# A change to a kernel

A Trainium2 kernel in raw Bass. Each change is traced through the code before it is run; then its result is given, and at the end why.

## The inputs

From the reference program:

~~~python
D_MODEL = 1024
BATCH = 1
SEQ = 256
DEPTH = 2
N_A = DEPTH // 2
N_B = DEPTH - N_A
CONV_W = 3
N_HEADS = 8
HEAD_DIM = D_MODEL // N_HEADS
BLOCK = 256
TOPK = 3
Q_CHUNK = 32
ROT_DIM = HEAD_DIM // 4
ROPE_THETA = 500000.0
MEM_LEN = 256
MEM_HEADS = 4
MEM_HEAD_DIM = D_MODEL // MEM_HEADS
D_FF = ((8 * D_MODEL + 3 * 256 - 1) // (3 * 256)) * 256
EPS = 1e-6
DEPTH_2 = 1
DN_HEADS = 8
DN_HEAD_DIM = 128
DN_WIDTH = DN_HEADS * DN_HEAD_DIM
CONV_K = 5
CHUNK = 64
MLA_HEADS = 8
Q_LORA = 512
KV_LORA = 256
NOPE_DIM = 128
ROPE_DIM = 64
V_DIM = 128
QK_DIM = NOPE_DIM + ROPE_DIM
MLA_WIDTH = MLA_HEADS * V_DIM
ROPE_THETA_2 = 10000.0
Q_BLOCK = 128
N_EXPERTS = 16
CAPACITY_FACTOR = 2
D_EXPERT = 1024
N_BRANCHES = 2
N_MOD = 6
IN_SPLITS = (3 * DN_WIDTH,
             DN_WIDTH,
             2 * DN_HEADS,
             2 * DN_HEADS,
             Q_LORA,
             KV_LORA,
             ROPE_DIM,
             N_BRANCHES * D_MODEL)
N_IN = sum(IN_SPLITS)
def setup_inputs(seed=0):
    out = dict(first_inputs(seed))
    for name, value in second_inputs(seed + 1).items():
        if name != "x":
            out[name + "_2"] = value
    return out
def setup_inputs(seed=0):
    import zlib
    import numpy as np
    out = dict(_drawn_inputs(seed))
    spreads = {}
    factors = {'norm_mem': 8.0,
     'norm_memkv': 8.0,
     'norm_ffn': 3.278,
     'norm_final': 2.714,
     'kv_norm': 8.0,
     'b_mod_2': 4.165,
     'g_mix_2': 5.612,
     'a_log_2': 2.745,
     'dn_o_gain_2': 8.0,
     'q_gain_2': 8.0,
     'w_uq_2': 3.131,
     'kv_gain_2': 8.0,
     'g_ffn_2': 5.005}
    for name, (base, spread) in spreads.items():
        noise = np.random.default_rng([zlib.crc32(name.encode()), seed]).standard_normal(out[name].shape)
        drawn = base * np.exp(spread * noise) if base else spread * noise
        out[name] = __import__('jax').numpy.asarray(drawn.astype(out[name].dtype))
    for name, factor in factors.items():
        out[name] = (out[name] * factor).astype(out[name].dtype)
    return out
~~~

## The kernel

This version passes the check below. Parts that the changes do not touch are left out, as marked.

~~~python
import math
import concourse.bass as bass
import numpy as np
from concourse import mybir
ALU = mybir.AluOpType
ACT = mybir.ActivationFunctionType
F32 = mybir.dt.float32
F32R = mybir.dt.float32r
I32 = mybir.dt.int32
AX_X = mybir.AxisListType.X
P = 128
EPS = 1e-6
# ... lines 13 to 16 left out
BANK = 512
SEQ = 256
D = 1024
KT = D // P
TT = SEQ // P
D_FF = 2816
FT = D_FF // P
ROT = 32
# ... lines 25 to 31 left out
N_EXP = 16
CAP = 2 * SEQ // N_EXP
# ... lines 34 to 38 left out
class Queue:
# ... lines 40 to 42 left out
    def do(self, fn, *after):
        self.n += 1
        def run(e):
            for sem, value in after:
                e.wait_ge(sem, value)
            fn(e).then_inc(self.sem, 1)
        self.ops.append(run)
        return (self.sem, self.n)
    def raw(self, fn):
        self.ops.append(fn)
# ... lines 53 to 59 left out
    def link_but_one(self, ins, last=False):
# ... lines 61 to 64 left out
def build(nc, A, out):
    sbuf_at = {}
    top = [0]
    def place(name, shape, dt, offset=None):
        size = 4 * int(np.prod(shape[1:]))
        if offset is None:
            offset = top[0]
            top[0] += (size + 31) // 32 * 32
        sbuf_at[name] = offset
        return nc.alloc_sbuf_tensor_at(name, list(shape), dt, offset=BASE + offset)
    BASE = (nc.sbuf_base + 63) // 64 * 64
    S = {n: nc.alloc_semaphore(n) for n in (
# ... lines 77 to 79 left out
    raw_in = [nc.alloc_semaphore(f"raw_in{s}") for s in range(RING)]
# ... lines 81 to 85 left out
    bank = [nc.alloc_psum_tensor(f"bank{b}", [P, BANK], F32) for b in range(8)]
    G = bank[:4]
    X = bank[4:]
    raw = [place(f"w_raw{s}", [P, CHUNK_W], F32) for s in range(RING)]
    whi = [place(f"w_hi{s}", [P, CHUNK_W], F32R) for s in range(RING)]
    wlo = [place(f"w_lo{s}", [P, CHUNK_W], F32R, offset=sbuf_at[f"w_raw{s}"]) for s in range(RING)]
    side = [place(f"w_mod{s}", [P, 2, D], F32) for s in range(RING)]
    ident = place("ident", [P, P], F32)
# ... lines 94 to 96 left out
    neg_half = place("neg_half", [P, 4], F32)
# ... lines 98 to 100 left out
    rope1 = place("rope1", [ROT, 2, SEQ], F32)
# ... lines 102 to 105 left out
    xn = place("xn", [P, TT, D], F32)
# ... lines 107 to 115 left out
        bank = 0
# ... lines 117 to 120 left out
        return (S["act_evac"], st.evac_a)
    def dve_evacs():
        return (S["dve_evac"], st.evac_v)
    bank_free = [[] for _ in range(4)]
    def finish(rows_done):
        stored = nc.alloc_semaphore("stored")
# ... lines 127 to 133 stand in the diff
            e.wait_ge(stored, 16 * TT)
        sp.raw(store)
        with nc.Block() as block:
            for engine, queue in ((block.tensor, pe), (block.scalar, act), (block.vector, dve),
                                  (block.gpsimd, pool), (block.sync, sp)):
                def run(e, queue=queue):
                    for op in queue.ops:
                        op(e)
                engine(run)
# ... lines 143 to 155 left out
        (dst, src), = parts
# ... lines 157 to 161 left out
    def load_chunks(n, source, base, beside=None):
        def run(e):
            def one(c, u):
                slot = (base + u) % RING
                m = base + c
                e.wait_ge(S["chunk_used"], m + 1)
                for dst, src in halves(source(c, raw[slot])):
                    e.dma_start(dst, src).then_inc(raw_in[slot], 16)
                if beside and c in beside:
                    beside[c](e)
            if beside:
                for c in range(n):
                    one(c, c % RING)
            else:
                loop(e, n, one)
        sp.raw(run)
    def hi_split(e, m, slot):
# ... lines 179 to 181 left out
        e.activation(whi[slot][:, 0:w], raw[slot][:, 0:w], ACT.Copy).then_inc(S["hi_ready"], 1)
# ... lines 183 to 191 left out
    def gemm(n, source, pe_chunk, act_chunk=None, dve_chunk=None, ready=(), act_ready=(),
# ... lines 193 to 200 left out
        st.bank = (b0 + n) % RING
        by_dve = dve_chunk is not None and banks_of != "act"
        evac, e0 = (S["dve_evac"], ev) if by_dve else (S["act_evac"], ea)
        free = [list(bank_free[(b0 + c) % RING]) for c in range(RING)]
        for c in range(max(0, n - RING), n):
            bank_free[(b0 + c) % RING] = [(evac, e0 + c + 1)]
# ... lines 207 to 231 left out
        def runner(split, chunk, waits, sem, evbase, links, chain):
            def run(e):
                def one(c, u):
                    splits(e, c, u, split)
                    if chunk is not None:
                        if isinstance(c, int) and c == 0:
                            for s_, v_ in waits:
                                e.wait_ge(s_, v_)
                        e.wait_ge(S["chunk_used"], RING + base + c + 1)
                        ch = Chain(e, chain[0], chain[1] + c * links)
                        chunk(e, c, (u + b0) % RING, ch).then_inc(sem, 1)
                        assert ch.k == links, (ch.k, links)
                if chunk is not None and n >= 2 * RING:
                    for s_, v_ in waits:
                        e.wait_ge(s_, v_)
                loop(e, n, one)
            return run
# ... lines 249 to 259 left out
    def chunk_in_parts(source, parts, bk=None, act_chunk=None, dve_chunk=None, act_ready=(), dve_ready=(), dve_links=0, by_dve=False):
        base, ea, ev, slot = st.n, st.evac_a, st.evac_v, st.n % RING
        bk = st.bank if bk is None else bk
# ... lines 263 to 266 left out
        st.bank = (bk + 1) % RING
        free = list(bank_free[bk])
        bank_free[bk] = [(S["dve_evac"], ev + 1) if by_dve else (S["act_evac"], ea + 1)]
# ... lines 270 to 314 left out
    def fm_chunk(bh, bl, width=256, kts=KT):
        def chunk(e, c, u, slot):
            for f in range(width // P):
                dst = G[u][:, f * SEQ:(f + 1) * SEQ]
                for k in range(kts):
                    if f == 0:
                        wait_tile(e, k)
                    lo, hi_ = k * width + f * P, k * width + (f + 1) * P
                    e.matmul(dst, whi[slot][:, lo:hi_], bh[:, k, :], start=(k == 0), stop=False)
                    e.matmul(dst, whi[slot][:, lo:hi_], bl[:, k, :], start=False, stop=False)
                    ins = e.matmul(dst, wlo[slot][:, lo:hi_], bh[:, k, :], start=False,
                                   stop=(k == kts - 1))
            return ins
        return chunk
    def tm_chunk(bh, bl, width=256, kts=KT):
        def chunk(e, c, u, slot):
            for t in range(TT):
                dst = G[u][:, t * width:(t + 1) * width]
                for k in range(kts):
                    if t == 0:
                        wait_tile(e, k)
                    xs = slice(t * P, (t + 1) * P)
                    w0, w1 = whi[slot][:, k * width:(k + 1) * width], wlo[slot][:, k * width:(k + 1) * width]
                    e.matmul(dst, bh[:, k, xs], w0, start=(k == 0), stop=False)
                    e.matmul(dst, bh[:, k, xs], w1, start=False, stop=False)
                    ins = e.matmul(dst, bl[:, k, xs], w0, start=False, stop=(k == kts - 1))
            return ins
# ... lines 342 to 366 left out
    def copy_tm(dst, width=256, first=0):
# ... lines 368 to 370 left out
    def add_tm(dst, width=256):
        def chunk(e, c, u, ch):
            d = dst[:, :, bass.ds(c * width, width)]
            return e.tensor_tensor(d, d, G[u][:, :].rearrange("p (t n) -> p t n", t=TT), ALU.add)
# ... lines 375 to 379 left out
    for n_, k_ in VROWS:
# ... lines 381 to 387 left out
    misc = nc.alloc_semaphore("vectors_in")
    mix_in = nc.alloc_semaphore("first_gain_in")
    x_in = nc.alloc_semaphore("x_in")
    pos_in = nc.alloc_semaphore("positions_in")
# ... lines 392 to 399 left out
    def load_vectors(e):
        for n_, k_ in VROWS[1:]:
# ... lines 402 to 410 left out
        for j, nm in enumerate(("positions", "positions_2")):
            e.dma_start(pos_i[:, j, :], A[nm].broadcast_to((ROPE_2, SEQ))).then_inc(pos_in, 16)
    MISC = (misc, 16 * (len(VROWS) + 4))
    t_ones = pool.do(lambda e: e.memset(ones[:, :], 1.0))
    t_nh = pool.do(lambda e: e.memset(neg_half[:, :], -0.5))
# ... lines 416 to 422 left out
    for sw, n_ in ((swap1, ROT), (swap2, ROPE_2)):
# ... lines 424 to 430 left out
    for n_ in range(4):
        dve.raw(lambda e, n_=n_: e.memset(small[:, 164 + n_:165 + n_], 0.0).then_inc(S["chunk_used"], 1))
    act.do(lambda e: e.activation(small[:, 160:161], neg_half[:, 0:1], ACT.Square), t_nh)
    for n_ in range(4):
        dve.raw(lambda e, n_=n_: e.memset(small[:, 179 + n_:180 + n_], 0.0).then_inc(S["act_evac"], 1))
        dve.raw(lambda e, n_=n_: e.memset(small[:, 168 + n_:169 + n_], 0.0).then_inc(S["dve_evac"], 1))
        dve.raw(lambda e, n_=n_: e.memset(small[:, 172 + n_:173 + n_], 0.0).then_inc(S["lo_ready"], 1))
# ... lines 438 to 441 left out
    def rstd_rows(src, ready, width, half=None, by_act=False):
# ... lines 443 to 448 left out
        b_ = act.do(lambda e: e.activation(xn[:, 1, 0:width], src[:, 1, :], ACT.Square,
                                           accum_out=ss[:, 1:2]), *(half or ready))
# ... lines 451 to 479 left out
    def split_features(toks, gain, bias, free, also=(), into=None, behind=None, whole=None):
# ... lines 481 to 513 left out
    def norm_to_features(src, ready, gain, bias, free, vector=None, whole=None):
# ... lines 515 to 518 left out
        return split_features(turn_rows(xn, rows), gain, bias, free, whole=whole)
    def attention(heads, kts, scale, score, v, pbuf, ptbuf, ready, causal=None, free=(), vector=None, beside=None):
# ... lines 521 to 530 left out
        def softmax(h, ts):
# ... lines 532 to 546 left out
            for t_ in range(TT):
                te = act.do(lambda e, t_=t_: e.activation(
                    p3[:, t_, :], src[:, t_, :], ACT.Exp, bias=nb[:, t_:t_ + 1], scale=scale,
                    accum_out=den[:, t_:t_ + 1]), t, *wfree)
# ... lines 551 to 633 left out
    mod_used = nc.alloc_semaphore("mod_used")
    side_in = [nc.alloc_semaphore(f"mod_in{s}") for s in range(RING)]
# ... lines 636 to 639 left out
        n_ = MOD_ORDER.index(v_)
# ... lines 641 to 647 left out
        n_ = MOD_ORDER.index(v_)
        free = list(bank_free[3]) + [t_cw] if j == 0 else []
# ... lines 650 to 668 left out
    mem_in = nc.alloc_semaphore("mem_in")
# ... lines 670 to 672 left out
    for t_ in range(TT):
# ... lines 674 to 714 left out
    for j, dst in enumerate((bpair[:, 0:8], bpair[:, 8:16], xgain)):
        dve.do(lambda e, j=j, dst=dst: e.tensor_copy(dst.rearrange("p (c h) -> p c h", h=2), by_pair[:, j, :, :]))
# ... lines 717 to 751 left out
    for j, (tab, n_) in enumerate(((rope1, ROT), (rope2, ROPE_2))):
# ... lines 753 to 774 left out
    def ffn(l, prepare=None, between=None, after_bank=None):
# ... lines 776 to 781 left out
        ta = act_evacs()
# ... lines 783 to 801 left out
        for b in DOWN_BANKS:
            t_, hf = b // 2, b % 2
# ... lines 804 to 812 left out
    down_bank = nc.alloc_semaphore("down_bank")
    down_n = {"n": 0}
    def down(n, source, beside, held):
        n0 = down_n["n"]
        down_n["n"] += 4
        free = [list(w) for w in bank_free]
        all_gated = dve_evacs()
        def chunk(e, c, u, slot):
            if c == 1:
                e.wait_ge(*all_gated)
            last = c == n - 1
            for kb in ([(kk, b) for b in DOWN_BANKS for kk in range(2)] if last else
                       [(kk, b) for kk in range(2) for b in DOWN_BANKS]):
                kk, b = kb
                if c == 0 and kk == 0:
                    for w in free[b]:
                        e.wait_ge(*w)
                k = 2 * c + kk
                for t_ in (b // 2,):
                    for hf in (b % 2,):
                        dst = G[2 * t_ + hf][:, :]
                        w0 = whi[slot][:, kk * D + hf * BANK:kk * D + (hf + 1) * BANK]
                        w1 = wlo[slot][:, kk * D + hf * BANK:kk * D + (hf + 1) * BANK]
                        xh, xl = a_hi[:, k, t_ * P:(t_ + 1) * P], a_lo[:, k, t_ * P:(t_ + 1) * P]
                        e.matmul(dst, xh, w0, start=(k == 0), stop=False)
                        e.matmul(dst, xh, w1, start=False, stop=False)
                        ins = e.matmul(dst, xl, w0, start=False, stop=(k == 2 * n - 1))
                if last and kk == 1 and b != DOWN_BANKS[-1]:
                    ins.then_inc(down_bank, 1)
            return ins
# ... lines 843 to 846 left out
    def gemm_straight(n, source, chunk, beside, held=0):
        base = st.n
        load_chunks(n, source, base, beside)
        def run_pe(e):
            for c in range(n):
                e.wait_ge(S["hi_ready"], base + c + 1)
                e.wait_ge(S["lo_ready"], RING + base + c + 1)
                chunk(e, c, c % RING, (base + c) % RING).then_inc(S["chunk_used"], 1)
        pe.raw(run_pe)
        def ahead(split, n):
            def run(e):
                loop(e, n, lambda c, u: split(e, base + c + AHEAD, (base + u + AHEAD) % RING))
# ... lines 859 to 882 left out
    tx, tx1, _ = ffn(0)
# ... lines 884 to 910 left out
    gt = place("gt", [P, 2, D], F32, offset=F0)
# ... lines 912 to 918 left out
    gt_in, gfin_in = nc.alloc_semaphore("gt_in"), nc.alloc_semaphore("gfin_in")
    def load_late(e):
        for w in mem_done:
            e.wait_ge(*w)
        for j, v_ in enumerate((2, 5)):
            e.dma_start(gtb[:, j, :], A["b_mod_2"][:, v_ * D:(v_ + 1) * D].broadcast_to((P, D))).then_inc(gt_in, 16)
        e.dma_start(gfin[:, :], A["norm_final"].rearrange("(a d) -> a d", a=1).broadcast_to((P, D))).then_inc(gfin_in, 16)
        for j, nm in enumerate(("a_log_2", "dt_bias_2")):
            e.dma_start(dtb[:, j, :], A[nm].rearrange("a b c -> a (b c)").broadcast_to((P, 16))).then_inc(gfin_in, 16)
    act.raw(load_late)
    def modulation_prepare():
        after = [all_used(), dve_evacs()]
# ... lines 931 to 999 left out
    dve.raw(lambda e, m=st.n + AHEAD - 1: lo_split(e, m, m % RING))
    for t_ in range(TT):
# ... lines 1002 to 1052 left out
    conv_silu = nc.alloc_semaphore("conv_silu")
    class Conv:
# ... lines 1055 to 1067 left out
        def chunk(self, c, in_parts=False):
            if c == 0:
                for b in range(2):
                    for o_ in (0, SEQ + 2):
                        self.tz = dve.do(lambda e, b=b, o_=o_: e.memset(pad[:, b, :, o_:o_ + 2], 0.0), *self.free)
            self.padded[c] = (S["act_evac"], st.evac_a + 1)
            self.turned[c] = (S["dve_evac"], st.evac_v + 1)
            if c:
                Conv.silus += 1
                self.silu[c - 1] = (conv_silu, Conv.silus)
            def act_pad(e, c_, u, ch):
                if c:
                    self.silu_of(e, c - 1)
                if c >= 2:
                    e.wait_ge(*self.turned[c - 2])
                return e.activation(pad[:, c % 2, :, 2:2 + SEQ], G[u][:, :].rearrange("p (k t) -> p k t", k=2), ACT.Copy)
            def dve_conv(e, c_, u, ch):
                e.wait_ge(*self.padded[c])
                if c >= 2:
                    e.wait_ge(*self.silu[c - 2])
                for w in range(CONV2):
                    for f in range(2):
                        k = (c // 2) * 8 + self.h0 + (c % 2) * 2 + f
                        y = cy[:, c % 2, f, :]
                        src = pad[:, c % 2, f, w:w + SEQ]
                        ins = (e.tensor_scalar(y, src, w5col(w, k), None, ALU.mult) if w == 0 else
                               e.scalar_tensor_tensor(out=y, in0=src, scalar=w5col(w, k), in1=y, op0=ALU.mult, op1=ALU.add))
                        if (w, f) != (CONV2 - 1, 1):
                            ch.link_but_one(ins, last=(w == CONV2 - 1))
                return ins
            if in_parts:
                return chunk_in_parts(self.source(c), [fm_part(h_hi, h_lo, f) for f in range(2)], act_chunk=act_pad,
                                      dve_chunk=dve_conv, dve_links=9, dve_ready=[self.tz])
            gemm(1, self.source(c), fm_chunk(h_hi, h_lo), act_chunk=act_pad, dve_chunk=dve_conv, dve_links=9, banks_of="act",
                 act_ready=[self.tz, *self.free] if c == 0 else [], dve_ready=[self.tz])
# ... lines 1103 to 1113 left out
        dst = slot[:, 0:KT * 96].rearrange("p (k n) -> p k n", k=KT)
# ... lines 1115 to 1121 left out
        for t_ in range(TT):
# ... lines 1123 to 1135 left out
    for j, (k0, k1) in enumerate(((0, 4), (4, 6))):
# ... lines 1137 to 1143 left out
        for k in range(k0, k1):
            g_ = col("q_gain_2", k) if j == 0 else col("kv_gain_2", k - 4)
# ... lines 1146 to 1182 left out
        for t_ in range(TT):
# ... lines 1184 to 1216 left out
        cs = slice(64 * b, 64 * b + 64)
        pool.do(lambda e, b=b, cs=cs: e.memset(blk[cs, cs], 1.0), t)
        pool.do(lambda e, b=b, cs=cs: e.memset(hal[cs, b, :], 1.0), t)
        t2 = pool.do(lambda e, b=b, cs=cs: e.memset(tri[cs, :, cs], 1.0), t)
        pool.do(lambda e, cs=cs: e.affine_select(out=id64[cs, :], in_=id64[cs, :], compare_op=ALU.not_equal,
                                                 fill=1.0, base=0, pattern=[[-1, CH]], channel_multiplier=1), t2)
        pool.do(lambda e, cs=cs: e.affine_select(out=tri[cs, 0, cs], in_=tri[cs, 0, cs], compare_op=ALU.is_ge,
                                                 fill=0.0, base=0, pattern=[[1, CH]], channel_multiplier=-1), t2)
        pool.do(lambda e, cs=cs: e.affine_select(out=tri[cs, 1, cs], in_=tri[cs, 1, cs], compare_op=ALU.is_ge,
                                                 fill=0.0, base=0, pattern=[[-1, CH]], channel_multiplier=1), t2)
# ... lines 1227 to 1273 left out
        bk = G[st.bank]
        w = [t1, t_masks, *bank_free[st.bank]]
        for t_ in range(TT):
# ... lines 1277 to 1288 left out
        bank_free[st.bank] = [t2, t3]
# ... lines 1290 to 1294 left out
        for kind, g_ in enumerate((be, eg)):
# ... lines 1296 to 1309 left out
    class Group:
# ... lines 1311 to 1389 left out
        def masks(self, bk, bfree, *free):
# ... lines 1391 to 1393 left out
            for n_, other in enumerate((kf, qf)):
                w = [self.t_unit, *bfree[n_]]
                for t_ in range(TT):
                    for h in range(4):
                        for b in range(2):
                            cs = slice(t_ * P + 64 * b, t_ * P + 64 * b + 64)
                            o_ = t_ * 256 + h * 64
# ... lines 1401 to 1408 left out
            for t_ in range(TT):
# ... lines 1410 to 1415 left out
                t_T = dve.do(lambda e, t_=t_: e.tensor_tensor(f4(Tm, t_), idb, f4(Tm, t_), ALU.subtract), t2)
# ... lines 1417 to 1427 left out
        def inverse(self, bk, bfree, turn_bank, hooks, scaled_free, *free):
# ... lines 1429 to 1470 left out
            def scaled_keys(turned, t_):
                from_, store, b, tp = turned[t_]
# ... lines 1473 to 1480 left out
            def scaled_values(turned, t_):
                from_, store, b, tp = turned[t_]
# ... lines 1483 to 1513 left out
        def recur(self, bk, bfree, *free):
# ... lines 1515 to 1519 left out
            t_s, t_out, t_k, t_o = [t_T], [t_T, *free], None, None
            t_in = [t for b in range(3) for t in bfree[b]]
            o_done = []
            for step in range(4):
                way = [(d_, *place_of(d_, step)) for d_ in range(2)]
                dst = early[:, step, :, :] if step < 2 else o_late[step - 2][:, :, :]
                if step:
# ... lines 1527 to 1538 left out
                    if step < 3:
                        for d_, t_, b, cs, tok_ in way:
                            for h in range(4):
                                g_ = t_ * 16 + d_ * 8 + h0 + h
                                t_dec = act.do(lambda e, d_=d_, h=h, b=b, g_=g_: e.activation(
                                    Sst[:, d_ * 4 + h, :], Sst[:, d_ * 4 + h, :], ACT.Copy, scale=glb[:, b, g_:g_ + 1]), tk, tq)
                    t_k = dve.do(lambda e, step=step: e.tensor_tensor(rr[:, :, :], w3(0), bc4(steps[:, 0, step, h0:h0 + 4]), ALU.mult),
                                 tk, t_T, gate_t["steps"], *free)
                    t_r = dve.do(lambda e, step=step: e.tensor_tensor(rr[:, :, :], vb[:, step, :, :], rr[:, :, :], ALU.subtract), t_k, t_vb)
                    t_o = dve.do(lambda e, dst=dst, step=step: e.tensor_tensor(dst, w3(1), bc4(steps[:, 1, step, h0:h0 + 4]), ALU.mult),
# ... lines 1549 to 1553 left out
                for h in range(4):
                    for d_, t_, b, cs, tok_ in way:
                        r_ = rr[cs, h, :] if step else vb[cs, 0, h, :]
                        tv = pe.do(lambda e, h=h, cs=cs, d_=d_, t_=t_, r_=r_: e.matmul(
# ... lines 1558 to 1603 left out
    def z_part(c, bk=None, pieces=2):
# ... lines 1605 to 1623 left out
        for _ in z_part(0):
# ... lines 1625 to 1631 left out
    def sig_tm(dst, func, first=0):
# ... lines 1633 to 1642 left out
    def mla_out(c):
        def chunk(e, c_, u, ch):
            cs = slice(c * 256, (c + 1) * 256)
            return e.tensor_tensor(merged[:, :, cs], G[u][:, :].rearrange("p (t n) -> p t n", t=TT), gat[:, :, cs], ALU.mult)
# ... lines 1647 to 1665 left out
    for _ in first_side:
# ... lines 1667 to 1670 left out
        st.bank = (b + 1) % RING
# ... lines 1672 to 1695 left out
        free = [group[0].t_T, group[0].t_vb, group[0].t_ks]
# ... lines 1697 to 1723 left out
    class OutNorm:
# ... lines 1725 to 1737 left out
        def lengths(self, by_act):
            sq_ = osq[self.grp]
            t = dve.do(lambda e: e.tensor_reduce(self.r0.rearrange("p (t h) -> p t h", t=TT), sq_[:, :, :, :], AX_X, ALU.add), self.t)
            t = dve.do(lambda e: e.tensor_scalar(self.r0, self.r0, 1.0 / P, EPS, ALU.mult, ALU.add), t)
# ... lines 1742 to 1744 left out
            else:
                self.tr = pool.do(lambda e: e.tensor_tensor(self.r1, self.r0, neg_half[:, 0:1].broadcast_to((P, 8)), ALU.pow),
                                  t, t_nh, pool_last())
        def scaled(self):
            rv = self.r1.rearrange("p (t h a) -> p t h a", t=TT, a=1)
            self.ts = {}
            for c in range(2):
                hs = slice(2 * c, 2 * c + 2)
                for t_ in range(TT):
                    self.ts[c] = dve.do(lambda e, hs=hs, t_=t_: e.tensor_tensor(
                        self.o[:, t_, hs, :], self.o[:, t_, hs, :], rv[:, t_, hs, :].broadcast_to((P, 2, P)), ALU.mult), self.tr, self.tz)
        def features(self, j, bk, *free):
            for kk in range(2):
                for t_ in range(TT):
                    tp = pe.do(lambda e, kk=kk, t_=t_: e.transpose(
                        bk[:, kk * SEQ + t_ * P:kk * SEQ + (t_ + 1) * P],
                        self.o[:, t_, 2 * j + kk, :], ident[:, :]), self.ts[j], *free)
# ... lines 1762 to 1766 left out
            th = act.do(lambda e: e.activation(hi, x3, ACT.Copy, scale=gain), tp)
# ... lines 1768 to 1772 left out
    def first_norm():
# ... lines 1774 to 1782 left out
        for j in range(2):
            b = st.bank
            st.bank = (b + 1) % RING
            bank_free[b] = [onorm[0].features(j, G[b], *bank_free[b])]
# ... lines 1787 to 1791 left out
    t_o = group[1].done
    onorm[1].squares(*t_o)
# ... lines 1794 to 1798 left out
    def dn_part(e, dst, slot, ks):
        for t in range(TT):
            xs = slice(t * P, (t + 1) * P)
# ... lines 1802 to 1819 left out
    dn_free = [list(bank_free[(st.bank + c) % RING]) for c in range(2)]
# ... lines 1821 to 1825 left out
    def merge(c):
        def chunk(e, c_, u, ch):
            if c:
                e.wait_ge(S["dve_evac"], ev_m + c)
            cs = slice(c * 256, (c + 1) * 256)
            ch.link(e.tensor_tensor(mt[:, c % 2, :, :], G[u][:, :].rearrange("p (t n) -> p t n", t=TT), ga[:, :, cs], ALU.mult))
            return e.tensor_tensor(merged[:, :, cs], merged[:, :, cs], mt[:, c % 2, :, :], ALU.add)
        return chunk
    def turn_columns(src, c, bk, *w):
        for kk in range(2):
            for t_ in range(TT):
                tp = pe.do(lambda e, kk=kk, t_=t_: e.transpose(
                    bk[:, kk * SEQ + t_ * P:kk * SEQ + (t_ + 1) * P],
                    src[:, t_, (2 * c + kk) * P:(2 * c + kk + 1) * P], ident[:, :]), *w)
# ... lines 1840 to 1842 left out
    def merged_features(c, t_in):
        tp = turn_columns(merged, c, X[c], t_in, xfree[c])
        x3 = X[c][:, :].rearrange("p (k t) -> p k t", k=2)
        dsl = slice(2 * c, 2 * c + 2)
        th = act.do(lambda e: e.activation(h_hi[:, dsl, :], x3, ACT.Copy), tp)
# ... lines 1848 to 1860 left out
    E, C = N_EXP, CAP
    NSLOT = 18
    first = st.n + 4
    ring_at = [sbuf_at[f"{n_}{(first + i) % RING}"] for i in range(RING) for n_ in ("w_raw", "w_hi")]
    wexp = [place(f"w_exp{i}", [P, 2, D], F32, offset=at)
            for i, at in enumerate((F0 + 24576, F0 + 32768, A0 + 16384, A0 + 24576, A0 + 32768, S0, S0 + 24576,
                                    S0 + 8192, S0 + 16384, *ring_at, XN))]
    e_in = [nc.alloc_semaphore(f"expert_in{s_}") for s_ in range(NSLOT)]
    def order():
        for x_ in range(E):
            for j in range(4):
                yield "w_gate_2", x_, j
            for j in range(4):
                yield "w_up_2", x_, j
            if x_:
                for j in range(4):
                    yield "w_down_2", x_ - 1, j
        for j in range(4):
            yield "w_down_2", E - 1, j
    def load_expert(e, n_):
        name, x_, j = list(order())[n_]
        e.dma_start(wexp[n_ % NSLOT][:, :, :],
                    A[name][0][x_][256 * j:256 * j + 256, :].rearrange("(p k) n -> p k n", k=2)).then_inc(e_in[n_ % NSLOT], 16)
# ... lines 1884 to 1886 left out
    rw_in = nc.alloc_semaphore("router_in")
    def early_experts(e):
        for w in t_o:
            e.wait_ge(*w)
        e.dma_start(rw[:, :, :], A["w_router_2"][0].rearrange("(k p) n -> p k n", p=P)).then_inc(rw_in, 16)
        for n_ in range(3):
            load_expert(e, n_)
    sp.raw(early_experts)
    def next_experts(c):
        def run(e):
            if c == 2:
                e.wait_ge(*t_gated)
            for n_ in ((3, 4), (5,), (6,))[c]:
                load_expert(e, n_)
        return {0: run} if c < 3 else None
    cE, m8, sm, iot = small[:, 64:80], small[0:E, 80:88], small[:, 88:96].rearrange("p (a t) -> p a t", a=4), small[:, 96:128]
    by_k = lambda v_: mcol[:, v_, :].rearrange("p (k a) -> p k a", a=1).broadcast_to((P, KT, E))
    xr = place("xr", [P, KT, SEQ], F32, offset=A0)
    jx = place("jx", [P, TT, D], F32, offset=A0 + 8192)
    cur = place("cur", [E, 2, SEQ], F32, offset=A0 + 40960)
    mk_ = place("mk_", [E, SEQ], F32, offset=A0 + 43008)
    zr = place("zr", [E, SEQ], F32, offset=A0 + 44032)
    t_z0r = pool.do(lambda e: e.memset(zr[:, :], 0.0), *t_o, pool_last())
    t_i = pool.do(lambda e: e.iota(iot, pattern=[[1, C]], base=1, channel_multiplier=0,
                                   allow_small_or_imprecise_dtypes=True), t_z0r)
    t = pool.do(lambda e: e.tensor_tensor(rwg[:, :, :], rw[:, :, :], by_k(2), ALU.mult), (rw_in, 16), *t_o, t_i)
    t_b = dve.do(lambda e: e.tensor_reduce(aff[:, 0, 0, :], rwg[:, :, :].rearrange("p k n -> p n k"), AX_X, ALU.add), t)
    t_rw = pool.do(lambda e: e.tensor_tensor(rwg[:, :, :], rw[:, :, :], by_k(3), ALU.mult), t_b)
    tp = pe.do(lambda e: e.matmul(X[0][:, 0:E], ones[:, :], aff[:, 0, 0, :], start=True, stop=True), t_b, xfree[0])
    t_cE = dve.do(lambda e: e.tensor_copy(cE, X[0][:, 0:E]), tp)
    xfree[0] = t_cE
    act.do(lambda e: e.activation(small[:, 177:178], neg_half[:, 0:1], ACT.Exp))
    def residual(c):
        def chunk(e, c_, u, ch):
            if c:
                e.wait_ge(S["dve_evac"], ev_r + c)
            cs = slice(c * 256, (c + 1) * 256)
            ch.link(e.tensor_tensor(mt[:, c % 2, :, :], G[u][:, :].rearrange("p (t n) -> p t n", t=TT),
                                    gt[:, 0:1, cs].broadcast_to((P, TT, 256)), ALU.mult))
            return e.tensor_tensor(x[:, :, cs], x[:, :, cs], mt[:, c % 2, :, :], ALU.add)
        return chunk
# ... lines 1928 to 1930 left out
    def row_squares(c, t_in):
        for t_ in range(TT):
            cs = slice(c * 256, (c + 1) * 256)
            if c < 3:
                t_sq.append(act.do(lambda e, t_=t_: e.activation(jx[:, t_, cs], x[:, t_, cs], ACT.Square,
                                                                 accum_out=ssq[:, t_, c:c + 1]), t_in, t_merged))
            else:
                t_sq.append(dve.do(lambda e, t_=t_: e.tensor_tensor_reduce(
                    out=jx[:, t_, cs], in0=x[:, t_, cs], in1=x[:, t_, cs], scale=1.0, scalar=0.0,
                    op0=ALU.mult, op1=ALU.add, accum_out=ssq[:, t_, c:c + 1]), t_in, t_merged))
    def raw_features(c, t_in):
        b = c % 2
# ... lines 1943 to 1948 stand in the diff
                tok = pe.do(lambda e, t_=t_, k=k: e.matmul(
                    X[2 + t_][:, 0:E], xr[:, k, t_ * P:(t_ + 1) * P], rwg[:, k, :],
                    start=(k == 0), stop=(k == KT - 1)), t_xr[c], t_rw, xfree[2 + t_])
        return tok
    for c in range(4):
        gemm(1, cols(A["w_out_2"][0], first=c * 256), tm_chunk(h_hi, h_lo), dve_chunk=residual(c), dve_links=1,
# ... lines 1955 to 1957 left out
            raw_features(c - 1, (S["dve_evac"], ev_r + c))
        if c > 1:
            router_part(c - 2)
    t_x1 = dve_evacs()
    row_squares(3, t_x1)
# ... lines 1963 to 1968 stand in the diff
    t_rs = pool.do(lambda e: e.tensor_tensor(rs, rq, neg_half[:, 0:2], ALU.pow), t, t_nh, pool_last())
    xeT = place("xeT", [P, KT, E * C], F32, offset=F0 + 8192)
    ye = place("ye", [P, E // 4, D], F32, offset=sbuf_at["h_hi"])
    Sa = place("Sa", [P, TT, E * C], F32R, offset=A0)
    SG = place("SG", [P, TT, E * C], F32, offset=A0 + 4096)
    GT = place("GT", [P, E // 4, SEQ], F32, offset=A0 + 8192)
    sg = [place(f"sg{j}", [P, KT * C], F32, offset=A0 + 12288 + 1024 * j) for j in range(2)]
    hx = [place(f"hx{j}", [P, KT * C], F32, offset=A0 + 14336 + 1024 * j) for j in range(2)]
    hT = [place(f"hT{j}", [P, 2, P], F32, offset=F0 + 41024 + 1024 * j) for j in range(2)]
    cap_free = [all_used(), t_x1]
    x_hi, x_lo = (buf[:, :, :].rearrange("p k t -> p (k t)").rearrange("p (t d) -> p t d", t=TT) for buf in (h_hi, h_lo))
    def rows_hi(t_):
        act.do(lambda e: e.activation(x_hi[:, t_, :], x[:, t_, :], ACT.Copy, scale=rs[:, t_:t_ + 1]), t_rs, all_used())
    def rows_lo(t_):
        tn = act.do(lambda e: e.activation(xn[:, t_, :], x[:, t_, :], ACT.Copy, scale=rs[:, t_:t_ + 1]), t_rs)
        return pool.do(lambda e: e.tensor_tensor(x_lo[:, t_, :], xn[:, t_, :], x_hi[:, t_, :].bitcast(F32), ALU.subtract), tn)
    rows_hi(0)
    t_rows = {}
    l3 = lambda t_: X[2 + t_][:, 0:E]
    col3 = lambda v_: v_.rearrange("p (t a) -> p t a", a=1).broadcast_to((P, TT, E))
    a0, a1 = aff[:, 0, :, :], aff[:, 1, :, :]
    for t_ in range(TT):
# ... lines 1991 to 1996 left out
    t_rows[0] = rows_lo(0)
    rows_hi(1)
    t_rows[1] = rows_lo(1)
    t = dve.do(lambda e: e.tensor_reduce(sm[:, 1, :], a0, AX_X, ALU.add), t)
    t = dve.do(lambda e: e.reciprocal(sm[:, 2, :], sm[:, 1, :]), t)
# ... lines 2002 to 2007 stand in the diff
        a_, b_ = r_ % 2, (r_ + 1) % 2
        t = dve.do(lambda e, a_=a_: e.max(m8, cur[:, a_, :]), t)
        t = dve.do(lambda e, a_=a_, b_=b_: e.match_replace(cur[:, b_, :], m8, cur[:, a_, :], -1.0), t)
    ps = cur[:, 1, :]
    t = dve.do(lambda e: e.tensor_scalar(mk_[:, :], cur[:, 0, :], 0.0, None, ALU.is_lt), t)
    t = dve.do(lambda e: e.tensor_tensor_scan(ps, mk_[:, :], zr[:, :], 0.0, ALU.add, ALU.add), t, t_z0r)
# ... lines 2014 to 2019 stand in the diff
    t_S = {}
    for t_ in range(TT):
        t_S[t_] = dve.do(lambda e, t_=t_: e.tensor_tensor(
            e4(Sa, t_), iot.rearrange("p (a c) -> p a c", a=1).broadcast_to((P, E, C)),
            a1[:, t_, :].rearrange("p (e a) -> p e a", a=1).broadcast_to((P, E, C)), ALU.is_equal), t, t_i, *cap_free)
# ... lines 2025 to 2031 stand in the diff
            tp = pe.do(lambda e, b=b, k=k, t_=t_, part=part, n_=n_: e.matmul(
                G[b][:, :], part[:, t_, (k // 2) * 256:(k // 2 + 1) * 256].rearrange("p (q h) -> p h q", h=2)[:, k % 2, :], Sa[:, t_, :],
                start=(n_ == 0), stop=(n_ == 3)), t_S[t_], t_rows[t_], *bank_free[b])
# ... lines 2035 to 2048 stand in the diff
        for n_ in range(7, NCH):
            if n_ == 7:
                e.wait_ge(*t_merged)
            elif 9 <= n_ < 17:
                e.wait_ge(S["chunk_used"], RING + first - 4 + (n_ - 9) // 2 + 1)
            elif n_ == 17:
                e.wait_ge(*t_rows[1])
            elif n_ >= NSLOT:
# ... lines 2057 to 2090 stand in the diff
                e.wait_ge(e_hT, x_)
            else:
                e.wait_ge(e_gates, 2)
            for c in range(2):
# ... lines 2095 to 2100 stand in the diff
                    ins = e.transpose((XD, XT)[g_ // 2][:, o_:o_ + P], SG[:, t_, g_ * P:(g_ + 1) * P], ident[:, :])
            ins.then_inc(e_gates, 1)
        def residual_in():
            for t_ in range(TT):
# ... lines 2105 to 2113 stand in the diff
            gate_up(x_)
            if x_ == 0:
                turn_gates()
            else:
                down(x_ - 1)
            turn_hidden(x_)
# ... lines 2120 to 2123 left out
        down(E - 1)
        group_out(E // 4 - 1)
    pe.raw(pe_experts)
    gf2 = place("gf2b", [P, D], F32, offset=A0)
    g2_in = nc.alloc_semaphore("g_final_in")
    def load_g2(e):
        for w in done_before:
            e.wait_ge(*w)
        e.dma_start(gf2[:, :], A["g_final_2"].rearrange("(a d) -> a d", a=1).broadcast_to((P, D))).then_inc(g2_in, 16)
    act.raw(load_g2)
    def act_experts(e):
        for w in done_before:
            e.wait_ge(*w)
        def silu(x_):
            e.wait_ge(*used("w_up_2", x_, 3))
            if x_ >= 2:
                e.wait_ge(e_hid, x_ - 1)
            e.activation(sg[x_ % 2][:, :], XG[x_ % 2][:, 0:W4], ACT.Silu).then_inc(e_silu, 1)
        def hidden_T(x_):
            e.wait_ge(e_turned, x_ + 1)
            if x_ >= 2:
                e.wait_ge(*used("w_down_2", x_ - 2, 3))
            e.activation(hT[x_ % 2][:, :, :], XT[:, 0:W4].rearrange("p (c q) -> p c q", c=2), ACT.Copy).then_inc(e_hT, 1)
        for x_ in range(E):
            silu(x_)
            if x_ == 0:
                e.wait_ge(e_gates, 1)
                for b in range(2):
                    ins = e.activation(GT[:, 2 * b:2 * b + 2, :], (XD, XT)[b][:, :].rearrange("p (g t) -> p g t", g=2), ACT.Copy)
                ins.then_inc(e_gates, 1)
            hidden_T(x_)
    act.raw(act_experts)
    def dve_experts(e):
        for w in done_before:
            e.wait_ge(*w)
        def hidden(x_):
            e.wait_ge(e_silu, x_ + 1)
            if x_ >= 2:
                e.wait_ge(e_turned, x_ - 1)
# ... lines 2163 to 2172 stand in the diff
                y(x_ - 1)
        y(E - 1)
# ... lines 2175 to 2199 stand in the diff
    f1 = np.float32(THETA_1) ** (-np.arange(0, ROT, 2, dtype=np.float32) / np.float32(ROT))
    f2 = np.float32(THETA_2) ** (-np.arange(ROPE_2 // 2, dtype=np.float32) / np.float32(ROPE_2 // 2))
    inv[:, 0] = np.tile(f1, 4)
    inv[:, 1] = np.tile(f2, 2)
    return {"inv_freq": inv}
def kernel(**inputs):
# ... lines 2206 to 2217 left out
~~~

## The check

Each version is built for the chip and then run in the instruction-level simulator with its race detector on. The run must end, and the outputs must be finite and agree with the reference within bounds. A version can fail by a data race, a semaphore race, a deadlock, NaN or inf, wrong values, a read of memory that it has not written, or a refusal by the build. The simulator fills memory that was never written with NaN and refuses most reads of bytes that still belong to an earlier tile.

## Change 1, to the kernel above

~~~diff
--- before.py
+++ after.py
@@ -127,7 +127,8 @@
         waits = [all_used(), dve_evacs(), act_evacs(), (S["pool_done"], pool.n)]
         def store(e):
             for t_ in range(TT):
-                e.wait_ge(*rows_done[t_])
+                for w in rows_done[t_]:
+                    e.wait_ge(*w)
                 e.dma_start(out[0][t_ * P:(t_ + 1) * P, :], x[:, t_, :]).then_inc(stored, 16)
             for w in waits:
                 e.wait_ge(*w)
@@ -1943,6 +1944,19 @@
         tp = turn_columns(x, c, X[b], t_in, xfree[b])
         t_xr[c] = xfree[b] = act.do(lambda e: e.activation(
             xr[:, 2 * c:2 * c + 2, :], X[b][:, :].rearrange("p (k t) -> p k t", k=2), ACT.Copy), tp, t_merged)
+    warm = place("warm", [P, 384], F32R, offset=sbuf_at["rope1"])
+    t_warm = act.do(lambda e: e.activation(warm[:, :].rearrange("p (a j) -> p a j", a=3),
+                                           ident[:, :].rearrange("p (a j) -> p a j", a=1).broadcast_to((P, 3, P)), ACT.Copy), *t_o)
+    def unread(e, bk, n):
+        for _ in range(n):
+            e.matmul(bk[:, 0:384], warm[:, 0:P], warm[:, :], start=True, stop=True)
+    def unread_in_G(n, *free):
+        waits = [t_warm, *free, *bank_free[3]]
+        def run(e):
+            for w in waits:
+                e.wait_ge(*w)
+            unread(e, G[3], n)
+        pe.raw(run)
     def router_part(c):
         for t_ in range(TT):
             for k in (2 * c, 2 * c + 1):
@@ -1963,6 +1977,7 @@
     raw_features(3, t_x1)
     router_part(2)
     t_log = router_part(3)
+    unread_in_G(5)
     rs, rq = small[:, 136:138], small[:, 138:140]
     t = dve.do(lambda e: e.tensor_reduce(rq, ssq, AX_X, ALU.add), *t_sq)
     t = dve.do(lambda e: e.tensor_scalar(rq, rq, 1.0 / D, EPS, ALU.mult, ALU.add), t)
@@ -2002,6 +2017,7 @@
     t_aff = dve.do(lambda e: e.tensor_tensor(a0, a0, col3(sm[:, 2, :]), ALU.mult), t)
     for t_ in range(TT):
         tp = pe.do(lambda e, t_=t_: e.transpose(X[1][0:E, t_ * P:(t_ + 1) * P], a0[:, t_, :], ident[:, :]), t_aff, xfree[1])
+    unread_in_G(17)
     t = dve.do(lambda e: e.tensor_copy(cur[:, 0, :], X[1][0:E, 0:SEQ]), tp, *cap_free)
     xfree[1] = t
     for r_ in range(C // 8):
@@ -2014,6 +2030,7 @@
     t = dve.do(lambda e: e.tensor_tensor(ps, ps, mk_[:, :], ALU.mult), t)
     for t_ in range(TT):
         tp = pe.do(lambda e, t_=t_: e.transpose(X[0][:, t_ * E:(t_ + 1) * E], ps[:, t_ * P:(t_ + 1) * P], ident[0:E, 0:E]), t, xfree[0])
+    unread_in_G(3)
     t = dve.do(lambda e: e.tensor_copy(a1, X[0][:, 0:TT * E].rearrange("p (t n) -> p t n", t=TT)), tp)
     xfree[0] = t
     e4 = lambda buf, t_: buf[:, t_, :].rearrange("p (e c) -> p e c", e=E)
@@ -2025,7 +2042,27 @@
     for t_ in range(TT):
         t_SG = dve.do(lambda e, t_=t_: e.tensor_tensor(
             e4(SG, t_), e4(Sa, t_).bitcast(F32), a0[:, t_, :].rearrange("p (e a) -> p e a", a=1).broadcast_to((P, E, C)), ALU.mult), t_S[t_])
+    e_used, e_silu, e_hid, e_turned, e_hT, e_yev, e_gates, e_out = (nc.alloc_semaphore(n_) for n_ in (
+        "expert_chunk_used", "expert_silu", "expert_hidden", "expert_turned", "expert_hidden_T",
+        "expert_y_dve", "gates_turned", "expert_group_out"))
+    XG, XD, XT = X[0:2], X[2], X[3]
+    chunk_at = {key: n_ for n_, key in enumerate(order())}
+    W4 = D // 4
+    def expert_chunk(e, name, x_, j, dst, lhs):
+        n_ = chunk_at[name, x_, j]
+        e.wait_ge(e_in[n_ % NSLOT], 16 * (n_ // NSLOT + 1))
+        for kk in range(2):
+            for c in range(4):
+                ins = e.matmul(dst[32 * c:32 * c + 32, :], lhs(2 * j + kk),
+                               wexp[n_ % NSLOT][:, kk, c * W4:(c + 1) * W4],
+                               start=(j == 0 and kk == 0), stop=(j == 3 and kk == 1))
+        ins.then_inc(e_used, 1)
     xe_at = {}
+    def first_gate(j):
+        def run(e):
+            e.wait_ge(*xe_at[2 * j + 1])
+            expert_chunk(e, "w_gate_2", 0, j, XG[0][:, 0:W4], lambda k: xeT[:, k, 0:C])
+        pe.raw(run)
     for k in range(KT):
         b = k % 4
         for n_, (t_, part) in enumerate((t_, part) for t_ in range(TT) for part in (x_hi, x_lo)):
@@ -2035,14 +2072,12 @@
         xe_at[k] = act.do(lambda e, b=b, k=k: e.activation(xeT[:, k, :], G[b][:, :], ACT.Identity,
                                                            bias=xbias[:, k:k + 1], scale=xgain[:, k:k + 1]), tp, *cap_free)
         bank_free[b] = [xe_at[k]]
+        if k in (2, 4, 6):
+            first_gate(k // 2 - 1)
+    first_gate(3)
     done_before = [(S["pe_done"], pe.n), (S["act_done"], act.n), (S["dve_done"], dve.n), act_evacs(), dve_evacs()]
     act.do(lambda e: e.activation(small[:, 178:179], neg_half[:, 0:1], ACT.Silu))
     NCH = 12 * E
-    e_used, e_silu, e_hid, e_turned, e_hT, e_yev, e_gates, e_out = (nc.alloc_semaphore(n_) for n_ in (
-        "expert_chunk_used", "expert_silu", "expert_hidden", "expert_turned", "expert_hidden_T",
-        "expert_y_dve", "gates_turned", "expert_group_out"))
-    XG, XD, XT = X[0:2], X[2], X[3]
-    chunk_at = {key: n_ for n_, key in enumerate(order())}
     def used(name, x_, j):
         return (e_used, chunk_at[name, x_, j] + 1)
     def sp_experts(e):
@@ -2057,34 +2092,31 @@
                 e.wait_ge(e_used, n_ - NSLOT + 1)
             load_expert(e, n_)
     sp.raw(sp_experts)
-    W4 = D // 4
     def pe_experts(e):
-        e.wait_ge(*t_SG)
-        def chunk(name, x_, j, dst, lhs):
-            n_ = chunk_at[name, x_, j]
-            if n_ < 4:
-                e.wait_ge(*xe_at[2 * j + 1])
-            e.wait_ge(e_in[n_ % NSLOT], 16 * (n_ // NSLOT + 1))
-            for kk in range(2):
-                for c in range(4):
-                    ins = e.matmul(dst[32 * c:32 * c + 32, :], lhs(2 * j + kk),
-                                   wexp[n_ % NSLOT][:, kk, c * W4:(c + 1) * W4],
-                                   start=(j == 0 and kk == 0), stop=(j == 3 and kk == 1))
-            ins.then_inc(e_used, 1)
         def gate_up(x_):
             if x_ >= 2:
                 e.wait_ge(e_hid, x_ - 1)
             for name, o_ in (("w_gate_2", 0), ("w_up_2", W4)):
                 for j in range(4):
-                    chunk(name, x_, j, XG[x_ % 2][:, o_:o_ + W4], lambda k: xeT[:, k, x_ * C:(x_ + 1) * C])
+                    if x_ == 0 and o_ == 0:
+                        continue
+                    expert_chunk(e, name, x_, j, XG[x_ % 2][:, o_:o_ + W4], lambda k: xeT[:, k, x_ * C:(x_ + 1) * C])
+                    if x_ == E - 1:
+                        unread(e, XG[E % 2], 4)
         def down(x_):
             e.wait_ge(e_hT, x_ + 1)
-            if x_:
+            if x_ == E - 1:
+                into = XG[E % 2]
+            elif x_:
                 e.wait_ge(e_yev, x_)
+                into = XD
             else:
                 e.wait_ge(e_gates, 2)
+                into = XD
             for j in range(4):
-                chunk("w_down_2", x_, j, XD[:, 0:W4], lambda k: hT[x_ % 2][:, k % 2, (k // 2) * C:(k // 2 + 1) * C])
+                expert_chunk(e, "w_down_2", x_, j, into[:, 0:W4], lambda k: hT[x_ % 2][:, k % 2, (k // 2) * C:(k // 2 + 1) * C])
+                if x_ == E - 1:
+                    unread(e, XT, (0, 2, 5, 6)[j])
         def turn_hidden(x_):
             e.wait_ge(e_hid, x_ + 1)
             if x_:
@@ -2095,6 +2127,7 @@
                 ins = e.transpose(XT[:, c * P:(c + 1) * P], hx[x_ % 2][:, :].rearrange("p (q h) -> p h q", h=2)[:, c, :], ident[:, :])
             ins.then_inc(e_turned, 1)
         def turn_gates():
+            e.wait_ge(*t_SG)
             for g_ in range(E // 4):
                 for t_ in range(TT):
                     o_ = (g_ % 2) * SEQ + t_ * P
@@ -2105,9 +2138,9 @@
                 for hf in range(2):
                     e.matmul(G[2 * t_ + hf][:, :], ident[:, :], x[:, t_, hf * BANK:(hf + 1) * BANK], start=True, stop=False)
         def group_out(g_):
-            e.wait_ge(e_yev, 4 * g_ + 4)
-            for t_ in range(TT):
-                for hf in range(2):
+            for hf in range(2):
+                e.wait_ge(e_yev, 4 * g_ + 4 + (hf if g_ == E // 4 - 1 else 0))
+                for t_ in range(TT):
                     e.matmul(G[2 * t_ + hf][:, :], GT[:, g_, t_ * P:(t_ + 1) * P], ye[:, g_, hf * BANK:(hf + 1) * BANK],
                              start=False, stop=(g_ == E // 4 - 1)).then_inc(e_out, 1)
         for x_ in range(E):
@@ -2163,10 +2196,12 @@
             e.tensor_tensor(hx[x_ % 2][:, :], sg[x_ % 2][:, :], XG[x_ % 2][:, W4:2 * W4], ALU.mult).then_inc(e_hid, 1)
         def y(x_):
             e.wait_ge(*used("w_down_2", x_, 3))
+            from_ = XG[E % 2] if x_ == E - 1 else XD
             for c in range(4):
                 ins = e.tensor_tensor(ye[32 * (x_ % 4):32 * (x_ % 4) + 32, x_ // 4, c * W4:(c + 1) * W4],
-                                      XD[32 * c:32 * c + 32, 0:W4], gt[32 * c:32 * c + 32, 1, c * W4:(c + 1) * W4], ALU.mult)
-            ins.then_inc(e_yev, 1)
+                                      from_[32 * c:32 * c + 32, 0:W4], gt[32 * c:32 * c + 32, 1, c * W4:(c + 1) * W4], ALU.mult)
+                if c == 3 or (c == 1 and x_ == E - 1):
+                    ins.then_inc(e_yev, 1)
         for x_ in range(E):
             hidden(x_)
             if x_:
@@ -2175,25 +2210,26 @@
     dve.raw(dve_experts)
     outs = E // 4 * 4
     msq, rstd = small[:, 128:132], small[:, 136:138]
+    inv_rms, gained_rows, squared = {}, {}, {}
+    for n_, (hf, t_) in enumerate((hf, t_) for hf in range(2) for t_ in range(TT)):
+        cs = slice(hf * BANK, (hf + 1) * BANK)
+        summed = (e_out, outs - 4 + n_ + 1)
+        squared[t_] = act.do(lambda e, t_=t_, hf=hf, cs=cs: e.activation(
+            xn[:, t_, cs], G[2 * t_ + hf][:, :], ACT.Square, scale=D ** -0.5, accum_out=msq[:, 2 * t_ + hf:2 * t_ + hf + 1]), summed)
+        gained_rows[t_, hf] = dve.do(lambda e, t_=t_, hf=hf, cs=cs: e.tensor_tensor(
+            x[:, t_, cs], G[2 * t_ + hf][:, :], gf2[:, cs], ALU.mult), summed, (g2_in, 16))
+        if hf:
+            t = dve.do(lambda e, t_=t_: e.scalar_tensor_tensor(
+                out=rstd[:, t_:t_ + 1], in0=msq[:, 2 * t_:2 * t_ + 1], scalar=EPS, in1=msq[:, 2 * t_ + 1:2 * t_ + 2],
+                op0=ALU.add, op1=ALU.add), squared[t_])
+            inv_rms[t_] = pool.do(lambda e, t_=t_: e.tensor_tensor(rstd[:, t_:t_ + 1], rstd[:, t_:t_ + 1], neg_half[:, 0:1], ALU.pow), t, t_nh)
     rows_done = []
     for t_ in range(TT):
-        for hf in range(2):
-            cs = slice(hf * BANK, (hf + 1) * BANK)
-            t = act.do(lambda e, t_=t_, hf=hf, cs=cs: e.activation(
-                xn[:, t_, cs], G[2 * t_ + hf][:, :], ACT.Square, scale=D ** -0.5, accum_out=msq[:, 2 * t_ + hf:2 * t_ + hf + 1]),
-                (e_out, outs - 4 + 2 * t_ + hf + 1))
-        t = dve.do(lambda e, t_=t_: e.scalar_tensor_tensor(
-            out=rstd[:, t_:t_ + 1], in0=msq[:, 2 * t_:2 * t_ + 1], scalar=EPS, in1=msq[:, 2 * t_ + 1:2 * t_ + 2],
-            op0=ALU.add, op1=ALU.add), t)
-        t = pool.do(lambda e, t_=t_: e.tensor_tensor(rstd[:, t_:t_ + 1], rstd[:, t_:t_ + 1], neg_half[:, 0:1], ALU.pow), t, t_nh)
-        rows_done.append(t)
-    for t_ in range(TT):
-        for hf in range(2):
-            cs = slice(hf * BANK, (hf + 1) * BANK)
-            t = dve.do(lambda e, t_=t_, hf=hf, cs=cs: e.scalar_tensor_tensor(
-                out=x[:, t_, cs], in0=G[2 * t_ + hf][:, :], scalar=rstd[:, t_:t_ + 1], in1=gf2[:, cs],
-                op0=ALU.mult, op1=ALU.mult), rows_done[t_], (g2_in, 16))
-        rows_done[t_] = t
+        ta = act.do(lambda e, t_=t_: e.activation(x[:, t_, 0:BANK], x[:, t_, 0:BANK], ACT.Copy, scale=rstd[:, t_:t_ + 1]),
+                    inv_rms[t_], gained_rows[t_, 0])
+        tv = dve.do(lambda e, t_=t_: e.tensor_scalar(x[:, t_, BANK:2 * BANK], x[:, t_, BANK:2 * BANK], rstd[:, t_:t_ + 1], None, ALU.mult),
+                    inv_rms[t_], gained_rows[t_, 1])
+        rows_done.append([ta, tv])
     return finish(rows_done)
 def constants():
     inv = np.zeros((ROPE_2, 2), np.float32)
~~~

### Trace

1. The hunks, in order.
 - `finish`: `rows_done[t_]` becomes a list of waits.
 - `warm` [128,384] F32R lies on `rope1`. `unread` and `unread_in_G` are dummy matmuls.
 - `unread_in_G(5)`, `(17)`, `(3)` write G[3].
 - The expert semaphores, `XG/XD/XT`, `W4` and `expert_chunk` move up. `first_gate(j)` runs between the `xeT` groups into X[0].
 - `pe_experts` loses its opening `t_SG` wait. Expert 15's `down` goes to `XG[0]`, with dummies into X[0] and X[3].
 - `turn_gates` gains the `t_SG` wait.
 - `group_out` puts `hf` outermost with a split `e_yev` wait.
 - `y(15)` reads X[0] and increments `e_yev` twice.
 - The tail has ACT squares and DVE gain products on the same G banks, then the row scaling.

2. Does `warm` fit, and who writes it? `rope1` is [32,2,256] F32, so 2048 bytes per partition; `warm` needs 1536. ACT writes it from `ident` viewed [128,1,128] broadcast to [128,3,128], after `*t_o`. `load_late` and `early_experts` iterate `t_o`-style lists in the same way. `rope1` has ROT rows and belongs to the first rotation; its last reader is left out. `unread_in_G` waits `t_warm`. The later dummies in `pe_experts` follow that wait on the same PE queue. Both operands are F32R and the output has 384 columns, under 512.

3. Can the G[3] dummies overwrite live data? The call captures `*bank_free[3]` after the output projection, which is the DVE evacuation of that bank. The three calls precede `k = 3`, whose group opens with `start=(n_ == 0)`, on PE, where matmuls complete in program order. Router sums are in X[2] and X[3], transposes in X[1] and X[0]. No live group shares G[3].

4. `first_gate` by hand.
 - After k=2 comes j=0: it waits `xe_at[1]` and reads `xeT` k=0,1. ACT made k=0 before k=1.
 - After k=4, j=1 waits `xe_at[3]`. After k=6, j=2 waits `xe_at[5]`. The last call, j=3, waits `xe_at[7]`.
 - Chunks 0 to 3 use slots 0 to 3, waiting `e_in` ≥ 16. `early_experts` loads 0 to 2 and `next_experts(0)` loads 3 and 4.
 No cycle is visible: each `xe_at` waited for comes from matmuls earlier in the PE queue.

5. Is X[0] free then? Its last reader is DVE's copy into `a1`. `t_S[t_]` waits on that token, and every `xeT` matmul waits `t_S[t_]`, so PE has passed the copy before j=0. `xeT` occupies F0+8192 for 16384 bytes, ending at F0+24576, where slot 0 begins.

6. The removed waits. `n_ < 4` waits went to `first_gate`; the up chunks follow `first_gate(3)` and its `xe_at[7]`, which also covers `residual_in`'s reuse of G. The removed `t_SG` guarded SG and the router banks X[2], X[3]; `turn_gates` now carries it before writing XD and XT. X[1] is first written by expert 1, after that.
 `e_used` counts remain in `order()`: gate 0 gives 1 to 4, up 0 gives 5 to 8, and so on.

7. Could the dummies of `gate_up(15)` overwrite X[0] before `hidden(14)` reads it? Its own wait is only `e_hid` ≥ 14, which covers `hidden(13)`. But `turn_hidden(14)` comes earlier on PE with `e.wait_ge(e_hid, x_ + 1)`, that is 15. `hidden(14)` itself waits `e_silu` ≥ 15, so ACT has finished with X[0] too. The suspicion closes there.

8. `down(15)` into X[0] drops the `e_yev` wait because it no longer uses XD. It keeps `e_hT` ≥ 16, so `hidden_T(15)` has read XT before the 2, 5 and 6 dummies enter XT. Nobody reads XT afterwards. `start=True` on the dummies clears bits only in X[0] or X[3]; the open groups at those moments are in X[1], then X[0], and G.

9. `e_yev`: experts 0 to 14 give 15. `y(15)` gives 16 after c=1 and 17 after c=3. `group_out(3)` waits 16 for hf=0, reading `ye` columns 0 to 511 (c=0,1), and 17 for hf=1. Groups 0 to 2 wait 4, 8, 12 as before. DVE is a strict FIFO, so c=0 precedes c=1.

10. `e_out`: the last group raises it to 13, 14, 15, 16 for banks 0, 2, 1, 3. The tail enumerates (hf,t_) as (0,0),(0,1),(1,0),(1,1), with `outs - 4 + n_ + 1` = 13 to 16. The banks `2 * t_ + hf` match.

11. Tail data flow. DVE writes x after `summed`; PE's `residual_in` reads of x come earlier on PE. `squared[t_]` ends as the hf=1 token, which follows hf=0 on ACT, so both `msq` columns exist. `ta` waits Pool's `inv_rms` and `gained_rows[t_, 0]`; `tv` waits `gained_rows[t_, 1]`. They scale disjoint halves of x, and the store waits for both. `gf2` is covered by `g2_in` ≥ 16. `gained_rows` has one PSUM and one SBUF input, which is legal on VectorE. xn doubles as slot 17, whose PE reads precede `e_out`.

12. Do ACT and DVE meet in one G bank? `squared` and `gained_rows` for n_=0 both wait `e_out` ≥ 13 and read G[0]; nothing orders them, and they can overlap. The Trainium skill's PSUM page says two engines on one bank and quadrant collide on silicon, reads included. Both are reads, so no value depends on their order and no write is missed. PE is writing G[2] then, another bank. The hazard stays open for hardware. Whether the simulator's check counts an unordered pair of reads as a bank conflict is not settled by the printed lines.

13. Weighing. Slots, counters and write-before-read chains all close. The riskiest new write is the dummy stream into X[0] at expert 15, closed by `turn_hidden(14)`'s `e_hid` wait. The one residue is the read-read pair in the tail, which would appear as a bank conflict if counted. With no conflicting write anywhere and correct values, a pass is the likelier forecast, with that pair as the main doubt.

Verdict before the run: it passes the check (chance of passing: 69 in 100).

### Result

The version failed with a data race.

~~~text
PsumBankConflict: PSUM bank conflict (core 0): DVE READ(bank0) and the earlier Activation READ(bank0) both use PSUM bank 0, partitions 0-31, and nothing orders them: the earlier instruction is Activation instruction #753 and engine DVE is only synchronized with Activation instructions through #752.
Prior Instruction I-14836 : ACT Activation wait:S[expert_group_out]>=13 out=[dt.float32@xn_78_set:[[2048, 128], [1, 512]], dt.float32@small_68_set+128:[[192, 128], [1, 1]]] in=[dt.float32@bank0_set:[[512, 128], [1, 512]], 0, 0.03125, 0] func=ActivationFunctionType.Square  update:S[act_done]++1
Current Instruction I-17791 : DVE TensorTensor wait:S[g_final_in]>=16 out=[dt.float32@x_75_set:[[2048, 128], [1, 512]]] in=[dt.float32@bank0_set:[[512, 128], [1, 512]], dt.float32@gf2b_215_set:[[1024, 128], [1, 512]]] op=AluOpType.mult  update:S[dve_done]++1
~~~

## Trying a fix

Step 12 found it: in bank0, Activation instruction #753 (`squared`) and the DVE `gained_rows` product share only `expert_group_out`>=13. DVE has seen Activation through #752. The repair must order all four such pairs; a `squared[t_]` wait in `gained_rows` does that inside the loop.

~~~diff
--- before.py
+++ after.py
@@ -2218,5 +2218,5 @@
             xn[:, t_, cs], G[2 * t_ + hf][:, :], ACT.Square, scale=D ** -0.5, accum_out=msq[:, 2 * t_ + hf:2 * t_ + hf + 1]), summed)
         gained_rows[t_, hf] = dve.do(lambda e, t_=t_, hf=hf, cs=cs: e.tensor_tensor(
-            x[:, t_, cs], G[2 * t_ + hf][:, :], gf2[:, cs], ALU.mult), summed, (g2_in, 16))
+            x[:, t_, cs], G[2 * t_ + hf][:, :], gf2[:, cs], ALU.mult), summed, squared[t_], (g2_in, 16))
         if hf:
             t = dve.do(lambda e, t_=t_: e.scalar_tensor_tensor(
~~~

At each call `squared[t_]` holds the token of the same `t_` and `hf`, so every DVE product follows the ACT square on its bank. No square waits on DVE, so no cycle arises, and the later row scaling keeps its tokens. No count or space changes. The stop came in the tail, so little unchecked code remains; the `rstd` chain and the halves of `x` are the places where a hidden fault could still show. Chance of passing: 93 in 100.

The patched version passed the check.

The run confirms that ordering the DVE product behind the ACT square clears the conflict; the patched version was not run on a chip. The patch cures the fault on all four G banks. It gives up the overlap of a product with the square on its own bank and with the squares before it; a product may still overlap a later square on another bank. DVE's `summed` is now redundant, since `squared[t_]` already follows it.

## Why change 1 failed

The Trainium skill's PSUM page decides: two engines on one bank and quadrant collide, reads included, and colliding readers mostly get wrong data. The earlier kernel also read each bank from both engines, but its DVE product waited `rows_done[t_]`, which followed the square through `rstd` and the Pool power. On a chip the values read would be at risk whenever the reads overlap; this kernel was not run on one.

The trace in hindsight. Step 12 found the pair and then discounted it: "Both are reads, so no value depends on their order". That is false of a pair that may overlap: the page it cites says that colliding reads return wrong data, and step 12 itself repeats "reads included". The question it left open, whether the simulator's check counts such a pair, is answered by the message: it does. "With no conflicting write anywhere and correct values" in step 13 carries the same error into the verdict: the first half holds, but the second does not follow from it, since two reads can collide without a write.

Step 12 also did not set the removed wait on `rows_done[t_]` beside the new one.

The counts of steps 5, 9 and 10 hold: `xeT` ending at F0+24576, `e_yev` 16 and 17, `e_out` 13 to 16. Step 13's "main doubt" was the fault itself, and the patched version showed no second one.

To carry over. When a read or write of PSUM is added, moves to another engine or loses a wait, check that a wait, direct or through a chain of waits, orders it against every other engine's access to that bank and quadrant, reads included; a shared wait on the producer orders neither reader against the other.
